# A change to a kernel

A Trainium2 kernel in Tile for eight cores. Each change is traced through the code before it is run; then its result is given, and at the end why.

## The inputs

From the reference program:

~~~python
D_MODEL = 2048
BATCH = 1
SEQ = 256
DEPTH = 1
D_MIX = D_MODEL
D_ATTN = D_MIX // 2
D_SSM = D_MIX - D_ATTN
HEAD_DIM = 128
N_HEADS = D_ATTN // HEAD_DIM
N_KV = 2
HEADS_PER_KV = N_HEADS // N_KV
D_KV = N_KV * HEAD_DIM
CMP_LEN = 32
CMP_STRIDE = 16
CMP_HIDDEN = HEAD_DIM
SEL_BLOCK = 64
N_SELECT = 16
WINDOW = 512
WIN_Q_BLOCK = 128
SEL_Q_BLOCK = 32
N_BUCKETS = 32
MAX_DISTANCE = 128
SSM_GROUP = 16
SSM_GROUPS = D_SSM // SSM_GROUP
SSM_STATE = 64
D_FF = 5632
EPS = 1e-6
N_IN = D_ATTN + 6 * D_KV + 3 * N_HEADS + D_SSM
NEG = -1e30
kernel_name = "hymba_nsa_s5_macaron_block"
~~~

The reference program's inputs, by name, type and shape, before any split over the cores:

~~~text
x: bfloat16 [1, 256, 2048]
ffn1_norm: bfloat16 [1, 2048]
ffn1_w1: bfloat16 [1, 2048, 5632]
ffn1_w3: bfloat16 [1, 2048, 5632]
ffn1_w2: bfloat16 [1, 5632, 2048]
mix_norm: bfloat16 [1, 2048]
w_in: bfloat16 [1, 2048, 3608]
cmp_pe_k: bfloat16 [1, 32, 128]
cmp_w1_k: bfloat16 [1, 4096, 128]
cmp_b1_k: bfloat16 [1, 128]
cmp_w2_k: bfloat16 [1, 128, 128]
cmp_pe_v: bfloat16 [1, 32, 128]
cmp_w1_v: bfloat16 [1, 4096, 128]
cmp_b1_v: bfloat16 [1, 128]
cmp_w2_v: bfloat16 [1, 128, 128]
rel_bias: bfloat16 [32, 8]
ssm_lam_re: bfloat16 [1, 64, 64]
ssm_lam_im: bfloat16 [1, 64, 64]
ssm_log_step: bfloat16 [1, 64]
ssm_b_re: bfloat16 [1, 64, 64, 16]
ssm_b_im: bfloat16 [1, 64, 64, 16]
ssm_c_re: bfloat16 [1, 64, 16, 64]
ssm_c_im: bfloat16 [1, 64, 16, 64]
ssm_d: bfloat16 [1, 1024]
glu_w: bfloat16 [1, 1024, 1024]
glu_b: bfloat16 [1, 1024]
w_out: bfloat16 [1, 2048, 2048]
ffn2_norm: bfloat16 [1, 2048]
ffn2_w1: bfloat16 [1, 2048, 5632]
ffn2_w3: bfloat16 [1, 2048, 5632]
ffn2_w2: bfloat16 [1, 5632, 2048]
final_norm: bfloat16 [2048]
~~~

## The kernel

This version passes the check below. Parts that the changes do not touch are left out, as marked.

~~~python
import math
LOG = []
import ml_dtypes
import numpy as np
import concourse.bass as bass
from concourse import mybir
BF = mybir.dt.bfloat16
HF = mybir.dt.float16
F32 = mybir.dt.float32
ACT = mybir.ActivationFunctionType
ALU = mybir.AluOpType
AX = mybir.AxisListType
MESH = ("core_a", "core_b", "hbm")
NH = 2
T = 256 // NH
EPS = 1e-6
PS = 2.0 ** -6
NEG = -1e30
MAGIC = 12582912.0
GC = math.sqrt(2.0 / math.pi)
L = 8
DEPTH = 3
DEPTH2 = 4
C = 32
Cn = C // NH
ORDER = ("D1B D2A D2B finA fssA fs2A finB aA fssB fs2B nA *14 bA nB n2A e1A e5A aB n2B e1B e6A bB e6B e2B e5B sA e2A c5A s2A peA c6A gtB s3A sB s2B dA c5B e3A gA s3B yA gtA qA g4A c6B y2A e4A kA g2A y4A tA hA h2A t2A dB h4A k2A e3B qB h3A t3A e4B pA p2A zA gB g4B z2A kB oA yB tB z3A y2B g2B k2B t2B y4B hB h2B *13 wA *4 w2A t3B pB p2B h4B w3A zB h3B TA z2B oB w4A z3B *10 w5A *42 wB NA w2B N2A U2A w3B w4B w5B E2A NB U0A U1A E0A X0A N2B U0B E1A U1B X1A U2B E0B X2A U5A E1B U5B X0B U3A X1B E5A X5A E2B E3A U4A E5B X3A F1A E4A X5B U4B E4B F2A U3B X4A X4B F3A E3B X2B X3B F1B TB R1A F4A RA F2B F3B O1A OA R1B F4B RB O2A O1B OB O2B")
def input_shard_spec():
    col3 = (None, None, MESH)
    return {
        "ffn1_w1": col3, "ffn1_w3": col3, "ffn1_w2": col3,
        "ffn2_w1": col3, "ffn2_w3": col3, "ffn2_w2": col3,
        "mix_norm": (None, MESH), "ffn2_norm": (None, MESH), "final_norm": (MESH,),
        "rel_bias": (None, MESH),
        "ssm_lam_re": (None, MESH, None), "ssm_lam_im": (None, MESH, None),
        "ssm_log_step": (None, MESH),
        "ssm_b_re": (None, MESH, None, None), "ssm_b_im": (None, MESH, None, None),
        "ssm_c_re": (None, MESH, None, None), "ssm_c_im": (None, MESH, None, None),
        "ssm_d": (None, MESH), "glu_w": col3, "glu_b": (None, MESH), "w_out": col3,
    }
def _buckets():
    d = np.arange(256)
    nf = np.maximum(d, 1).astype(np.float32)
    large = 16 + (np.log(nf / np.float32(16)) / np.float32(math.log(8.0)) * np.float32(16)).astype(np.int32)
    large = np.minimum(large, 31)
    return np.where(d < 16, d, large)
def _consts():
    idn = np.eye(128, dtype=np.float32)
    cst = np.zeros((128, 297), np.float32)
    cst[:, 0:128] = np.eye(128)[::-1]
    s = np.arange(128)
    cst[:, 128:256] = ((s[:, None] // 64) == ((s[None, :] % 32) // 16))
    cst[:, 256:265] = np.arange(9)[None]
    cst[:, 265:297] = 8.0 * np.arange(32)[None]
    oh = np.zeros((33, 512), np.float32)
    bk = _buckets()
    for k in range(512):
        dist = 255 - k
        oh[bk[dist] if dist >= 0 else 32, k] = 1.0
    b = ml_dtypes.bfloat16
    return idn.astype(b), cst.astype(b), oh.astype(b)
def kernel(tc, ins, outs):
    nc = tc.nc
    V, S, G, PE, Q = nc.vector, nc.scalar, nc.gpsimd, nc.tensor, nc.sync
    out = outs[0]
    id_np, cst_np, oh_np = _consts()
    id_d = nc.inline_tensor(id_np, "id_tab")
    cst_d = nc.inline_tensor(cst_np, "cst_tab")
    oh_d = nc.inline_tensor(oh_np, "oh_tab")
    pid = Q.partition_id()
    pG = pid // 4
    pj = pid % 4
    vP = V.partition_id()
    vG = vP // 4
    P = tc.tile_pool
    with P(name="w", bufs=1) as wp, P(name="a", bufs=1) as ap, P(name="tmp", bufs=1) as tp, \
            P(name="psA", bufs=4, space=bass.MemoryType.PSUM) as psA, \
            P(name="psB", bufs=3, space=bass.MemoryType.PSUM) as psB, \
            P(name="psW", bufs=1, space=bass.MemoryType.PSUM) as psW, \
            P(name="dr", bufs=1, space=bass.MemoryType.DRAM) as dp:
        def pa(shape, dt=F32, tag="A"):
            pool = psA if tag == "A" else psB
            return pool.tile(shape, dt, tag=tag, name="ps" + tag)
        hr = range(NH)
        rs = [ap.tile([128, 8, 256], HF, name=f"rs{h}") for h in hr]
        hg = [ap.tile([128, 8, 256], HF, name=f"hg{h}") for h in hr]
        ss1 = [ap.tile([128, 8, 1], F32, name=f"ss1_{h}") for h in hr]
        ss2 = [ap.tile([128, 8, 1], F32, name=f"ss2_{h}") for h in hr]
        ss3 = [ap.tile([128, 8, 1], F32, name=f"ss3_{h}") for h in hr]
        nbs = [(0, 7), (7, 8)]
        cpall = [ap.tile([128, 8, 2 * nbs[h][1]], F32, name=f"cpall{h}") for h in hr]
        hall = [[ap.tile([128, 8, 2 * T], HF, name=f"hall{h}_{g}") for g in range(3)] for h in hr]
        def part(h, g, n, dt=None):
            v = hall[h][g][:].rearrange("p r t -> p (r t)")[:, n * 8 * T:(n + 1) * 8 * T]
            if dt is not None:
                v = v.bitcast(dt)
            return v.rearrange("p (r t) -> p r t", r=8)
        def piece(h, i, split=False):
            if split and i // 2 == 1:
                return part(h, 1, i % 2)
            return hall[h][i // 2][:, :, (i % 2) * T:(i % 2) * T + T]
        kvall = [part(h, 1, 0) for h in hr]
        aall = [part(h, 1, 1) for h in hr]
        yall = [part(h, 2, 0, BF) for h in hr]
        sall = [part(h, 2, 1, BF) for h in hr]
        shared = []
        for grp in (hg, hall[0], hall[1], ss1, ss2, ss3, cpall):
            shared += [t[:] for t in grp]
        with tc.collective(replica_groups=[list(range(8))], shared_outs=shared, sems=19 * NH) as cc, \
                tc.manual_schedule():
            semi = [0]
            def send(dst, src, **kw):
                s = cc.sems[semi[0]]
                semi[0] += 1
                inc = cc.remote_dma_broadcast_einops(dst, src, remote_sem=s, **kw)
                cc.wait_inc(s, inc, acquire=[dst])
            def bcast(dst, src):
                f = " ".join("abc"[:len(src.shape) - 1])
                send(dst, src, repeat=f"R p {f} -> S p R {f}")
            def a2a(dst, src):
                send(dst, src, rearrange="R p S f -> S p R f")
            dmas = []
            def ld(o, i, depth=0, split=True):
                n = o.shape[1]
                if split and depth in (DEPTH, DEPTH2) and len(o.shape) == 3 and n % 2 == 0 and o.shape[2] > 100:
                    ld1(o[:, 0:n // 2, :], i[:, 0:n // 2, :], depth)
                    o, i = o[:, n // 2:n, :], i[:, n // 2:n, :]
                ld1(o, i, depth)
            def ld1(o, i, depth):
                d = Q.dma_start(out=o, in_=i)
                if depth < 0:
                    return
                if depth:
                    tc.add_manual_dep(d.ins, dmas[-depth].ins.name,
                                      mybir.DependencyInfo(mybir.DependencyClass.Sync, mybir.DependencyReason.DATA),
                                      reason="load queue depth")
                dmas.append(d)
            idb = ap.tile([128, 128], BF, name="idb")
            idf = ap.tile([128, 128], F32, name="idf")
            idh = ap.tile([128, 128], HF, name="idh")
            onesf = ap.tile([128, 128], F32, name="onesf")
            onesb = ap.tile([128, 1], BF, name="onesb")
            mhalf = ap.tile([128, 2], F32, name="mhalf")
            cst = ap.tile([128, 297], BF, name="cst")
            jb = cst[:, 0:128]
            xoT = ap.tile([128, 2, 256], F32, name="xoT")
            h1 = ap.tile([128, 2, 256], F32, name="h1")
            R1 = ap.tile([128, 256], F32, name="R1")
            hid1 = ap.tile([128, NH, 6, T], HF, name="hid1")
            wu = wp.tile([128, 16, 128], BF, name="wu")
            wkv = wp.tile([128, 16, 128], BF, name="wkv")
            wc = wp.tile([128, 16, 67], BF, name="wc")
            wq = wp.tile([128, 16, 128], BF, name="wq")
            ep_ctx = P(name="early", bufs=1)
            ep = ep_ctx.__enter__()
            xr = ep.tile([128, 2, 2048], BF, name="xr")
            g1r = ep.tile([16, 128], BF, name="g1r")
            b1b = ap.tile([128, 2], BF, name="b1b")
            cw2 = ap.tile([128, 2, 128], BF, name="cw2")
            gm = ap.tile([128, 2, 2], BF, name="gm")
            gfb = ap.tile([128, 256], BF, name="gfb")
            lam = ep.tile([128, 2, 4], BF, name="lam")
            lsb = ep.tile([128, 4], BF, name="lsb")
            bcz = ep.tile([128, 2, 4, 2, 16], BF, name="bcz")
            cl = ep.tile([128, 2, 2, 64], BF, name="cl")
            dcol = ap.tile([128, 2], BF, name="dcol")
            rb = ap.tile([33, 1], BF, name="rb")
            ohb = ep.tile([33, 512], BF, name="ohb")
            xo = ep.tile([128, 2, 256], BF, name="xo")
            V.memset(onesf[:], 1.0)
            V.memset(onesb[:], 1.0)
            G.memset(mhalf[:], -0.5)
            G.memset(bcz[:], 0.0)
            peT = ap.tile([64, 2, 32], BF, name="peT")
            per = ap.tile([32, 2, 32], BF, name="per")
            G.memset(peT[:], 0.0)
            G.memset(rb[:], NEG)
            xv = ins["x"][0].rearrange("(a p) c -> p a c", p=128)
            def w13_tile(sfx):
                return wp.tile([128, 16, 1408], BF, name="w13" + sfx, tag="w13")
            def w13_loads(w, n1, n3):
                v1 = ins[n1][0].rearrange("(j p) c -> p j c", p=128)
                v3 = ins[n3][0].rearrange("(j p) c -> p j c", p=128)
                res = [[], []]
                for kc in range(4):
                    ks = slice(kc * 4, kc * 4 + 4)
                    res[0].append([(w[:, ks, 0:384], v1[:, ks, 0:384]), (w[:, ks, 384:832], v3[:, ks, 0:448])])
                    res[1].append([(w[:, ks, 832:1152], v1[:, ks, 384:704]), (w[:, ks, 1152:1408], v3[:, ks, 448:704])])
                return res
            def wsl(w, k, i, b):
                c0 = 768 if i == 5 else (b * 384 + i * 128 if i < 3 else 896 + b * 256 + (i - 3) * 128)
                return w[:, k, c0:c0 + 128]
            W2ROW = (0, 128, 256, 448, 576, 384)
            def w2_tiles(sfx):
                return [wp.tile([128, 8, 256], BF, name=f"w2_{i}{sfx}", tag=f"w2_{i}") for i in range(6)]
            def w2_load(w2, nm, depth):
                v = ins[nm][0].rearrange("(r q) c -> q r c", q=704)
                for i in range(6):
                    n = 128 if i < 5 else 64
                    ld(w2[i][0:n, :, :], v[W2ROW[i]:W2ROW[i] + n, :, :], depth)
            w13 = w13_tile("x")
            l1 = w13_loads(w13, "ffn1_w1", "ffn1_w3")
            w2 = w2_tiles("x")
            def small(o, i):
                G.dma_start(out=o, in_=i)
            for a, nm in enumerate(("re", "im")):
                small(lam[:, a, :], ins["ssm_lam_" + nm][0].rearrange("(m two) p -> (two p) m", two=2))
            for two in range(2):
                sl = slice(64 * two, 64 * two + 64)
                small(lsb[sl, :], ins["ssm_log_step"][0].rearrange("(m two) -> two m", two=2)[two, :].partition_broadcast(64))
            for two in range(2):
                sl = slice(64 * two, 64 * two + 64)
                for a, nm in enumerate(("re", "im")):
                    small(bcz[sl, a, :, two, :], ins["ssm_b_" + nm][0].rearrange("(m two) p h -> two p m h", two=2)[two])
            small(rb[0:32, :], ins["rel_bias"][:, :])
            small(ohb[:], oh_d[:, :])
            small(dcol[:, 0:1], ins["ssm_d"].rearrange("o f -> f o"))
            small(dcol[:, 1:2], ins["glu_b"].rearrange("o f -> f o"))
            for a, nm in enumerate(("mix_norm", "ffn2_norm")):
                small(gm[:, a, :], ins[nm][0].rearrange("(m p) -> p m", p=128))
            for a, nm in enumerate(("k", "v")):
                small(b1b[:, a:a + 1], ins["cmp_b1_" + nm].rearrange("o f -> f o"))
            ld(idb[:], id_d[:, :])
            ld(g1r[:], ins["ffn1_norm"][0].rearrange("(j p) -> j p", p=128))
            ld(xr[:, :, 0:512], xv[:, :, 0:512])
            ld(xr[:, :, 512:1024], xv[:, :, 512:1024])
            ld(cst[:], cst_d[:, :])
# ... lines 227 to 251 left out
            def rstd_from(ssq, n):
                ms = tp.tile([128, n], F32, name="ms", tag="ms", bufs=2)
                V.tensor_scalar(ms[:], ssq, PS * PS / 2048.0, PS * PS * EPS, ALU.mult, ALU.add)
                r = tp.tile([128, n], F32, name="rs", tag="rs", bufs=2)
                G.tensor_tensor(r[:], ms[:], mhalf[:, 0:n], op=ALU.pow)
                return r
            def bcast_rows(r, n, R, c0):
                ps = pa([128, n * 128], F32)
                for i in range(n):
                    dg = tp.tile([128, 128], F32, name="dg", tag="dg", bufs=2)
                    V.tensor_scalar(dg[:], idf[:], r[:, i:i + 1], None, ALU.mult)
                    PE.matmul(ps[:, i * 128:(i + 1) * 128], onesf[:], dg[:], start=True, stop=True)
                S.copy(R[:, c0:c0 + n * 128], ps[:])
            def hid_a(psg, psu, Rg, Ru, n, w, pool=None, bufs=2):
                pool = pool or ep
                g_ = pool.tile([128, w], F32, name="g_", tag="g_", bufs=bufs)
                V.tensor_tensor(g_[0:n, 0:w], psg, Rg, op=ALU.mult)
                th = pool.tile([128, w], F32, name="th", tag="th", bufs=bufs)
                S.activation(th[0:n, 0:w], g_[0:n, 0:w], ACT.Tanh, scale=0.5)
                u_ = pool.tile([128, w], F32, name="u_", tag="u_", bufs=bufs)
                V.scalar_tensor_tensor(u_[0:n, 0:w], psu, PS, Ru, ALU.mult, ALU.mult)
                return g_, th, u_
            def hid_b(gu, dst, n, w):
                g_, th, u_ = gu
                V.scalar_tensor_tensor(g_[0:n, 0:w], th[0:n, 0:w], 1.0, g_[0:n, 0:w], ALU.add, ALU.mult)
                gv, uv = g_[0:n, 0:w], u_[0:n, 0:w]
                if w == 256:
                    gv, uv = gv.rearrange("p (h t) -> p h t", h=NH), uv.rearrange("p (h t) -> p h t", h=NH)
                V.tensor_tensor(dst, gv, uv, op=ALU.mult)
            def hid_evict(psg, psu, Rg, Ru, dst, n, w):
                hid_b(hid_a(psg, psu, Rg, Ru, n, w), dst, n, w)
# ... lines 283 to 286 left out
            g1 = ap.tile([128, 16], F32, name="g1")
            V.tensor_scalar(g1[:], g1ps[:], PS, None, ALU.mult)
            xT = ep.tile([128, 16, 256], HF, name="xT")
            def xtrans(c):
                for kq in (2 * c, 2 * c + 1):
                    ps = pa([128, 2, 256], BF)
                    for k in range(2):
                        for tt in range(2):
                            PE.transpose(ps[:, k, tt * 128:tt * 128 + 128], xr[:, tt, (kq * 2 + k) * 128:(kq * 2 + k + 1) * 128], idb[:])
                    if kq % 2 == 0 or c >= 2:
                        V.tensor_tensor(xT[:, kq * 2:kq * 2 + 2, :], ps[:],
                                        g1[:, kq * 2:kq * 2 + 2].unsqueeze(2).broadcast_to([128, 2, 256]), op=ALU.mult)
                    else:
                        for k in range(2):
                            S.activation(xT[:, kq * 2 + k, :], ps[:, k, :], ACT.Copy, scale=g1[:, kq * 2 + k:kq * 2 + k + 1])
            sq0 = tp.tile([128, 2], F32, name="sq0")
            R0 = R1
            def xstats():
                for tt in range(2):
                    junk = ep.tile([128, 2048], BF, name="junk", tag="jk")
                    S.activation(junk[:], xr[:, tt, :], ACT.Square, accum_out=sq0[:, tt:tt + 1])
                return rstd_from(sq0[:], 2)
            def up1(accs, tiles, ks, korder=True):
                def mm(k, a_, i):
                    for b in range(2 if i < 5 else 1):
                        PE.matmul(a_[:, b * 256:(b + 1) * 256], wsl(w13, k, i, b), xT[:, k, :],
                                  start=(k == 0 and b == 0), stop=(k == 15 and (b == 1 or i == 5)))
# ... lines 314 to 321 left out
            def hid1_evict(a_, i):
                if i < 5:
                    hid_evict(a_[:, 0:256], a_[:, 256:512], R0[:], R0[:], hid1[:, :, i, :], 128, 256)
                else:
                    hid_evict(a_[64:128, 0:256], a_[0:64, 0:256], R0[64:128, :], R0[0:64, :], hid1[0:64, :, 5, :], 64, 256)
            dcf = ap.tile([128, 2], F32, name="dcf")
            H = ap.tile([128, 384], BF, name="H")
            cmask = ap.tile([128, 15], F32, name="cmask")
            A = ap.tile([128, 2, 9, 4], F32, name="Apow")
            Gn = ap.tile([128, 2, 9, 128], BF, name="Gn")
            ET = ap.tile([128, 2, 8, 128], BF, name="ET")
            Kd = ap.tile([128, 8, 128], BF, name="Kd")
            cosR = ap.tile([128, NH, 4, Cn], F32, name="cosR")
            sO = ap.tile([128, 2, NH, 4, Cn], F32, name="sO")
            rho = ap.tile([128, 2, 4, Cn], F32, name="rho")
            gmf = ap.tile([128, 2, 2], F32, name="gmf")
            D_ = {}
            def cpow_g():
                cpow, Cm = D_["g"]
                for q0 in (0, 3, 6):
                    cpow(G, Gn, q0, q0 + 3, Cm, 3, "b", True)
                    yield
            def prep():
                def t4(name, n=4):
                    return ep.tile([128, n], F32, name=name)
                lamf = ep.tile([128, 2, 4], F32, name="lamf")
# ... lines 348 to 354 left out
                magn = ep.tile([128, 9, 4], F32, name="magn")
# ... lines 356 to 360 left out
                vv = ep.tile([128, 41, 4], F32, name="vv")
                V.tensor_tensor(vv[:], thn[:].unsqueeze(1).broadcast_to([128, 41, 4]), mult, op=ALU.mult)
                trig = ep.tile([128, 3, 41, 4], F32, name="trig")
                rnd = ep.tile([128, 41, 4], F32, name="rnd")
                for a, (sc, of) in enumerate(((1.0, 0.0), (1.0, 0.25), (0.5, 0.0))):
                    va = ep.tile([128, 41, 4], F32, name="va", tag="va", bufs=2)
# ... lines 367 to 395 left out
                Bb = ep.tile([128, 2, 4, 32], F32, name="Bb")
                bt = ep.tile([128, 4, 32], F32, name="bt")
# ... lines 398 to 403 left out
                Bbb = ep.tile([128, 2, 128], BF, name="Bbb")
                V.tensor_copy(Bbb[:], Bb[:].rearrange("p a m x -> p a (m x)"))
                yield
                Cm = ep.tile([128, 2, 4, 32], F32, name="Cm")
# ... lines 408 to 411 left out
                Cn2 = ep.tile([128, 4, 32], F32, name="Cn2")
                V.tensor_scalar(Cn2[:], Cm[:, 1], -1.0, None, ALU.mult)
                En = ep.tile([128, 2, 8, 128], BF, name="En", tag="jk")
                def cpow(E, dst, n0, n, X, nch, tg, conj=False):
                    for q0 in range(n0, n, nch):
# ... lines 417 to 422 left out
                        t1 = ep.tile(shp, F32, name="t1", tag="cp1" + tg)
                        t2 = ep.tile(shp, F32, name="t2", tag="cp2" + tg)
# ... lines 425 to 466 left out
            def prep_bias():
                ps = pa([1, 512], F32)
                PE.matmul(ps[:], rb[:], ohb[:], start=True, stop=True)
                wv = ep.tile([1, 512], BF, name="wv")
                S.copy(wv[:], ps[:])
                wvd = dp.tile([1, 512], BF, name="wvd")
# ... lines 473 to 490 left out
            def send_hg(h, hres, gidx):
                c0 = h * T
                hgs = tp.tile([128, 2, T], HF, name="hgs", tag="hgs", bufs=2)
                V.tensor_tensor(hgs[:], hres[:, :, c0:c0 + T], gmf[:, gidx, :].unsqueeze(2).broadcast_to([128, 2, T]), op=ALU.mult)
                bcast(hg[h][:], hgs[:].rearrange("p m t -> p (m t)"))
            def ss_sq(h, hres):
                c0 = h * T
                sq = tp.tile([128, 2, T], BF, name="sq", tag="sq", bufs=2)
                S.activation(sq[:], hres[:, :, c0:c0 + T], ACT.Square)
                return sq
            def send_ss(h, sq, ssdst):
                ps = pa([128, 1], F32, "B")
                for mt in range(2):
                    PE.matmul(ps[:], sq[:, mt, :], onesb[:], start=(mt == 0), stop=(mt == 1))
                sv = tp.tile([128, 1], F32, name="sv", tag="sv", bufs=2)
                V.tensor_scalar(sv[:], ps[:], PS * PS / 2048.0, PS * PS * EPS / 8.0, ALU.mult, ALU.add)
                bcast(ssdst[:], sv[:])
            def rstd_recv(ssall):
                s = tp.tile([128, 1], F32, name="ssum", tag="ssum", bufs=2)
                V.tensor_reduce(s[:], ssall[:].rearrange("p r f -> p (r f)"), axis=AX.X, op=ALU.add)
                r = tp.tile([128, 1], F32, name="rs1", tag="rs1", bufs=2)
                G.tensor_tensor(r[:], s[:], mhalf[:, 0:1], op=ALU.pow)
                return r
            def rstd_rows(r, h, R):
                ps = pa([128, 128], F32, "B")
                PE.matmul(ps[:], r[:, 0:1].broadcast_to([128, 128]), idf[:], start=True, stop=True)
                S.copy(R[:, h * T:h * T + T], ps[:])
            D = [{}, {}]
            def hid_send(h, i, n):
                dst = piece(h, i, True) if n == 1 else hall[h][i // 2][:]
                bcast(dst, hid1[:, h, i:i + n, :].rearrange("p i t -> p (i t)"))
            def dn(h, rows):
                if 0 in rows:
                    D[h]["dacc"] = pa([128, 2, T], F32, "B")
                for i in rows:
                    kp = 128 if i < 5 else 64
                    src = piece(h, i, True)
                    for r in range(8):
                        for mt in range(2):
                            PE.matmul(D[h]["dacc"][:, mt, :], w2[i][0:kp, r, mt * 128:mt * 128 + 128], src[0:kp, r, :],
                                      start=(i == 0 and r == 0 and mt == 0), stop=(i == 5 and r == 7 and mt == 1))
            def fin1(h):
                sl = slice(h * T, h * T + T)
                V.scalar_tensor_tensor(h1[:, :, sl], D[h]["dacc"][:], 0.25 / PS, xoT[:, :, sl], ALU.mult, ALU.add)
                send_hg(h, h1, 0)
            def run(g, n=1):
                for _ in range(n):
                    next(g)
# ... lines 539 to 588 left out
            cw = lp.tile([64, 32, 128], BF, name="cw", tag="cw")
            glw = lp.tile([128, 8, 128], BF, name="glw")
            wo = lp.tile([128, 16, 256], BF, name="wo", tag="wo")
            U4 = lp.tile([128, 4, 256], BF, name="U4")
            G.memset(U4[:], 0.0)
            kcz = lp.tile([64, 2, 256], HF, name="kcz")
# ... lines 595 to 616 left out
            pec = lp.tile([128, 2], F32, name="pec")
            def s_pe(h):
                ps = pa([128, 2], F32, "B")
                for l in range(32):
                    PE.matmul(ps[:], cw[:, l, :], peT[:, :, l], start=(l == 0), stop=(l == 31))
                V.tensor_copy(pec[:], ps[:])
            uT = lp.tile([128, 256], BF, name="uT")
            qT = lp.tile([128, 256], HF, name="qT")
            glg = lp.tile([128, 256], F32, name="glg")
            Zs = lp.tile([128, 2, 4], F32, name="Zs")
            Xs = lp.tile([128, 2, 4, 32], BF, name="Xs")
            kvo = lp.tile([128, 4, 256], HF, name="kvo")
            vtok = lp.tile([128, 2, 2, 128], HF, name="vtok")
            kcT = lp.tile([128, 15], HF, name="kcT")
            hcv = lp.tile([128, 2, 15], HF, name="hcv")
            h2 = lp.tile([128, 2, 256], F32, name="h2")
            R2 = R1
            def gelu_a(src, n, w):
                q_ = lp.tile([128, T], F32, name="gq", tag="gq", bufs=3)[:, 0:w]
                V.scalar_tensor_tensor(q_[0:n, :], src, GC * 0.044715, src, ALU.mult, ALU.mult)
                V.scalar_tensor_tensor(q_[0:n, :], q_[0:n, :], GC, src, ALU.add, ALU.mult)
                S.activation(q_[0:n, :], q_[0:n, :], ACT.Tanh)
                return q_
            def gelu_b(q_, src, dst, n):
                V.scalar_tensor_tensor(dst, q_[0:n, :], 1.0, src, ALU.add, ALU.mult)
            SL = [slice(0, T), slice(T, 2 * T)]
            def proj(h, w, M):
                ps = pa([128, T], F32)
                for k in range(16):
                    PE.matmul(ps[0:M, :], w[:, k, 0:M], hg[h][:, k // 2, (k % 2) * 128:(k % 2) * 128 + 128], start=(k == 0), stop=(k == 15))
                return ps
            def s_a(h):
                D[h]["pu"] = proj(h, wu, 128)
            def s_b(h):
                D[h]["pc"] = proj(h, wc, 67)
            def s_d(h):
                D[h]["pk"] = proj(h, wkv, 128)
            def s_q(h):
                D[h]["pq"] = proj(h, wq, 128)
            def s_n(h):
                D[h]["r"] = rstd_recv(ss1[h])
            def s_n2(h):
                rstd_rows(D[h]["r"], h, R1)
            def s_e1(h):
                sl, pu = SL[h], D[h]["pu"]
                V.tensor_tensor(uT[:, sl], pu[:], R1[:, sl], op=ALU.mult)
            def s_e5(h):
                sl = SL[h]
                for m in range(4):
                    msl = slice(32 * m, 32 * m + 32)
                    if m < 2:
                        V.tensor_copy(U4[msl, m, sl], uT[msl, sl])
                    else:
                        S.copy(U4[msl, m, sl], uT[msl, sl])
            def s_e2(h):
                sl, pc = SL[h], D[h]["pc"]
                V.tensor_tensor(kcz[0:32, 0, sl], pc[0:32, :], R1[0:32, sl], op=ALU.mult)
                V.tensor_tensor(kcz[32:64, 1, sl], pc[32:64, :], R1[32:64, sl], op=ALU.mult)
            def s_e6(h):
                sl, pc = SL[h], D[h]["pc"]
                V.tensor_tensor(glg[64:67, sl], pc[64:67, :], R1[64:67, sl], op=ALU.mult)
            def s_e3(h):
                kvs = lp.tile([128, T], HF, name="kvs", tag="kvs", bufs=2)
                V.tensor_tensor(kvs[:], D[h]["pk"][:], R1[:, SL[h]], op=ALU.mult)
                bcast(kvall[h], kvs[:])
            def s_e4(h):
                V.scalar_tensor_tensor(qT[:, SL[h]], D[h]["pq"][:], 128.0 ** -0.5, R1[:, SL[h]], ALU.mult, ALU.mult)
            def s_s(h):
                sl = SL[h]
                sps = pa([128, 2, 4, Cn], F32, "B")
                first = True
                for a in range(2):
                    for i in range(L):
                        for m in range(4):
                            PE.matmul(sps[:, a, m, :], ET[:, a, L - 1 - i, :], U4[:, m, sl].rearrange("p (j i) -> p j i", i=L)[:, :, i],
                                      start=first, stop=(a == 1 and m == 3 and i == L - 1))
                            first = False
                D[h]["sps"] = sps
            def s_s2(h):
                j0, sps = h * Cn, D[h]["sps"]
                tA = tp.tile([128, 2, 4 * Cn], F32, name="tA", tag="tA", bufs=2)
                tB = tp.tile([128, 2, 4 * Cn], F32, name="tB", tag="tB", bufs=2)
                sv_ = sps[:].rearrange("p a m j -> p a (m j)")
                cb = cosR[:, h].rearrange("p m j -> p (m j)").unsqueeze(1).broadcast_to([128, 2, 4 * Cn])
                s0 = sO[:, 0, h].rearrange("p m j -> p (m j)").unsqueeze(1).broadcast_to([128, 2, 4 * Cn])
                V.tensor_tensor(tA[:], sv_, cb, op=ALU.mult)
                V.tensor_tensor(tB[:], sv_, s0, op=ALU.mult)
                V.tensor_tensor(tA[:, 0], tA[:, 0], tB[:, 1], op=ALU.add)
                V.tensor_tensor(tA[:, 1], tA[:, 1], tB[:, 0], op=ALU.subtract)
                t4_ = tA[:].rearrange("p a (m j) -> p a m j", m=4)
                if h > 0:
                    tC = tp.tile([128, 2, 4], F32, name="tC", tag="tC")
                    V.tensor_tensor(tC[:], Zs[:], rho[:, :, :, 1], op=ALU.mult)
                    V.tensor_tensor(t4_[:, :, :, 0], t4_[:, :, :, 0], tC[:], op=ALU.add)
                D[h]["tA"], D[h]["tB"] = tA, tB
            def s_s3(h):
                j0, tA, tB = h * Cn, D[h]["tA"], D[h]["tB"]
                cb = cosR[:, h].rearrange("p m j -> p (m j)").unsqueeze(1).broadcast_to([128, 2, 4 * Cn])
                zt = tp.tile([128, 2, 4 * Cn], F32, name="zt", tag="zt", bufs=2)
                V.tensor_tensor_scan(zt[:].rearrange("p a f -> p (a f)"), rho[:].rearrange("p a m j -> p (a m j)"),
                                     tA[:].rearrange("p a f -> p (a f)"), 0.0, ALU.mult, ALU.add)
                if h == 0:
                    V.tensor_copy(Zs[:], zt[:].rearrange("p a (m j) -> p a m j", m=4)[:, :, :, Cn - 1])
                V.tensor_tensor(tA[:], zt[:], cb, op=ALU.mult)
                V.tensor_tensor(tB[:], zt[:], sO[:, :, h].rearrange("p a m j -> p a (m j)"), op=ALU.mult)
                for a in range(2):
                    V.tensor_tensor(Xs[:, a, :, j0:j0 + Cn], tA[:, a].rearrange("p (m j) -> p m j", m=4),
                                    tB[:, 1 - a].rearrange("p (m j) -> p m j", m=4), op=ALU.add)
            def s_c5(h):
                n0, nb = nbs[h]
                cps = pa([128, 2, nb], F32)
                for l in range(32):
                    q0 = 16 * n0 + l
                    PE.matmul(cps[:], cw[:, l, :], kcz[:, :, q0:q0 + 16 * (nb - 1) + 1:16], start=(l == 0), stop=(l == 31))
                D[h]["cps"] = cps
            def s_c6(h):
                nb, cps = nbs[h][1], D[h]["cps"]
                cpv = tp.tile([128, 2, nb], F32, name="cpv", tag="cpv", bufs=2)
                V.tensor_tensor(cpv[:], cps[:], pec[:].unsqueeze(2).broadcast_to([128, 2, nb]), op=ALU.add)
                bcast(cpall[h][:], cpv[:].rearrange("p a n -> p (a n)"))
# ... lines 737 to 750 left out
            def s_y2(h):
                yps = D[h]["yps"]
                ys = tp.tile([128, T], BF, name="ys", tag="ys", bufs=2)
                yf = lp.tile([128, T], F32, name="yf", tag="yf", bufs=2)
                S.copy(yf[:], yps[:].rearrange("p j i -> p (j i)"))
                D[h]["ys"], D[h]["yf"] = ys, yf
                D[h]["yq"] = gelu_a(yf[:], 128, T)
            def s_y4(h):
                ys = D[h]["ys"]
                gelu_b(D[h]["yq"], D[h]["yf"][:], ys[:], 128)
                bcast(yall[h], ys[:])
            def s_k(h):
                sl = SL[h]
                V.tensor_copy(kvo[:, :, sl], kvall[h][:, bass.ds(vG * 4, 4), :])
            def s_k2(h):
                sl = SL[h]
                psv = pa([128, 2, 128], HF, "B")
                for b in range(2):
                    PE.transpose(psv[:, b, :], kvo[:, 2 * b + 1, sl], idh[:])
                S.copy(vtok[:, :, h, :], psv[:])
            def s_gt(h):
                sl = SL[h]
                psg = pa([128, 3], F32, "B")
                PE.transpose(psg[:], glg[64:67, sl], idf[64:67, 64:67])
                gt = tp.tile([128, 3], F32, name="gt", tag="gt", bufs=2)
                S.activation(gt[:], psg[:], ACT.Tanh, scale=0.5)
                V.tensor_scalar(gt[:], gt[:], 0.5, 0.5, ALU.mult, ALU.add)
                D[h]["gt"] = gt
            def s_t(h):
                sl, ns = SL[h], 128 * (h + 1)
                sp2 = pa([128, 2, 256], F32, "B")
                hb_ = H[:, 128 - 128 * h:128 - 128 * h + ns]
                PE.matmul(sp2[:, :, 0:ns], jb, hb_.unsqueeze(1).broadcast_to([128, 2, ns]), start=True, stop=False)
                for b in range(2):
                    PE.matmul(sp2[:, b, 0:ns], qT[:, sl], kvo[:, 2 * b, 0:ns], start=False, stop=(b == 1))
                D[h]["sp2"] = sp2
            def s_t2(h):
                ns, sp2, gt = 128 * (h + 1), D[h]["sp2"], D[h]["gt"]
                mx = tp.tile([128, 2], F32, name="mx", tag="mx", bufs=2)
                V.tensor_reduce(mx[:], sp2[:, :, 0:ns], axis=AX.X, op=ALU.max, negate=True)
                sm = tp.tile([128, 2], F32, name="sm", tag="sm", bufs=2)
                pb = lp.tile([128, 2, 256], HF, name="pb", tag="pb", bufs=2)
                for b in range(2):
                    S.activation(pb[:, b, 0:ns], sp2[:, b, 0:ns], ACT.Exp, bias=mx[:, b:b + 1], accum_out=sm[:, b:b + 1])
                D[h]["pb"], D[h]["sm"] = pb, sm
            def s_t3(h):
                sm, gt = D[h]["sm"], D[h]["gt"]
                V.tensor_scalar(sm[:], sm[:], 1e-30, None, ALU.max)
                V.reciprocal(sm[:], sm[:])
                dgs = lp.tile([128, 2, 128], HF, name="dgs", tag="dgs", bufs=2)
                for b in range(2):
                    V.tensor_scalar(dgs[:, b, :], idh[:], sm[:, b:b + 1], gt[:, 1 + b:2 + b], ALU.mult, ALU.mult)
                D[h]["dgs"] = dgs
            def s_p(h):
                pb, dgs = D[h]["pb"], D[h]["dgs"]
                pst = pa([128, 2, 2, 128], F32, "B")
                for b in range(2):
                    for s_ in range(h + 1):
                        PE.matmul(pst[:, b, s_, :], pb[:, b, s_ * 128:s_ * 128 + 128], dgs[:, b, :],
                                  start=(b == 0 and s_ == 0), stop=(b == 1 and s_ == h))
                D[h]["pst"] = pst
            def s_p2(h):
                pst = D[h]["pst"]
                pT = lp.tile([128, 2, 2, 128], HF, name="pT", tag="pT", bufs=2)
                S.copy(pT[:, :, 0:h + 1, :], pst[:, :, 0:h + 1, :])
                D[h]["pT"] = pT
            def s_g(h):
                n0, nb = nbs[h]
                hs_ = tp.tile([128, 2, nb], F32, name="chs", tag="chs", bufs=2)
                hsum = tp.tile([128, 2 * nb], F32, name="hsum", tag="hsum", bufs=2)
                V.tensor_reduce(hsum[:], cpall[h][:, bass.ds(vG * 4, 4), :].rearrange("p r f -> p f r"), axis=AX.X, op=ALU.add)
                V.tensor_tensor(hs_[:], hsum[:].rearrange("p (a n) -> p a n", a=2), b1b[:].unsqueeze(2).broadcast_to([128, 2, nb]), op=ALU.add)
                D[h]["hs"] = hs_
                D[h]["gq"] = gelu_a(hs_[:].rearrange("p a n -> p (a n)"), 128, 2 * nb)
            def s_g4(h):
                n0, nb = nbs[h]
                V.scalar_tensor_tensor(hcv[:, :, n0:n0 + nb], D[h]["gq"].rearrange("p (a n) -> p a n", a=2), 1.0, D[h]["hs"][:], ALU.add, ALU.mult)
            def s_g2(h):
                n0, nb = nbs[h]
                nn = n0 + nb
                psk = pa([128, nb], F32)
                PE.matmul(psk[:], cw2[:, 0, :], hcv[:, 0, n0:n0 + nb], start=True, stop=True)
                V.tensor_scalar(kcT[:, n0:n0 + nb], psk[:], 0.5, None, ALU.mult)
                psv2 = pa([15, 128], F32)
                PE.matmul(psv2[0:nn, :], hcv[:, 1, 0:nn], cw2[:, 1, :], start=True, stop=True)
                vcb = lp.tile([15, 128], HF, name="vcb", tag="vcb", bufs=2)
                V.tensor_scalar(vcb[0:nn, :], psv2[0:nn, :], 0.5, None, ALU.mult)
                D[h]["vcb"] = vcb
            def s_h(h):
                sl, nn = SL[h], sum(nbs[h])
                psc = pa([128, 15], F32, "B")
                o_ = 159 - 128 * h
                PE.matmul(psc[:, 0:nn], jb, H[:, o_:o_ + 16 * (nn - 1) + 1:16], start=True, stop=False)
                PE.matmul(psc[:, 0:nn], qT[:, sl], kcT[:, 0:nn], start=False, stop=True)
                D[h]["psc"] = psc
            def s_h2(h):
                nn, psc, gt = sum(nbs[h]), D[h]["psc"], D[h]["gt"]
                mxc = tp.tile([128, 1], F32, name="mxc", tag="mxc", bufs=2)
                V.tensor_reduce(mxc[:], psc[:, 0:nn], axis=AX.X, op=ALU.max, negate=True)
                smc = tp.tile([128, 1], F32, name="smc", tag="smc", bufs=2)
                sc_ = tp.tile([128, 15], F32, name="sc_", tag="sc_", bufs=2)
                pcb = tp.tile([128, 15], HF, name="pcb", tag="pcb", bufs=2)
                D[h]["smc"], D[h]["sc"], D[h]["pcb"] = smc, sc_, pcb
                if h == 0:
                    S.activation(sc_[:, 0:nn], psc[:, 0:nn], ACT.Exp, bias=mxc[:])
                else:
                    S.activation(sc_[:, 0:nn], psc[:, 0:nn], ACT.Exp, bias=mxc[:], accum_out=smc[:])
            def s_h4(h):
                nn, gt, smc, sc_, pcb = sum(nbs[h]), D[h]["gt"], D[h]["smc"], D[h]["sc"], D[h]["pcb"]
                if h == 0:
                    V.tensor_tensor(sc_[:, 0:nn], sc_[:, 0:nn], cmask[:, 0:nn], op=ALU.mult)
                    V.tensor_reduce(smc[:], sc_[:, 0:nn], axis=AX.X, op=ALU.add)
                V.tensor_scalar(smc[:], smc[:], 1e-30, None, ALU.max)
                V.reciprocal(smc[:], smc[:])
                V.tensor_scalar(pcb[:, 0:nn], sc_[:, 0:nn], smc[:], gt[:, 0:1], ALU.mult, ALU.mult)
            def s_h3(h):
                nn, pcb = sum(nbs[h]), D[h]["pcb"]
                pstc = pa([15, 128], HF, "B")
                PE.transpose(pstc[0:nn, :], pcb[:, 0:nn], idh[:])
                pcT = tp.tile([15, 128], HF, name="pcT", tag="pcT", bufs=2)
                S.copy(pcT[0:nn, :], pstc[0:nn, :])
                D[h]["pcT"] = pcT
            def s_o(h):
                nn, vcb, pcT, pT = sum(nbs[h]), D[h]["vcb"], D[h]["pcT"], D[h]["pT"]
                aps = pa([128, T], F32)
                first = True
                for b in range(2):
                    for s_ in range(h + 1):
                        PE.matmul(aps[:], vtok[:, b, s_, :], pT[:, b, s_, :], start=first, stop=False)
                        first = False
                PE.matmul(aps[:], vcb[0:nn, :], pcT[0:nn, :], start=False, stop=True)
                asb = lp.tile([128, T], HF, name="asb", tag="asb", bufs=2)
                S.activation(asb[:], aps[:], ACT.Copy, scale=4.0)
                bcast(aall[h], asb[:])
            def s_z(h):
                zps = pa([128, T], F32)
                for r in range(8):
                    PE.matmul(zps[:], glw[:, r, :], yall[h][:, r, :], start=(r == 0), stop=(r == 7))
                D[h]["zps"] = zps
            def s_z2(h):
                zps, ys = D[h]["zps"], D[h]["ys"]
                zt2 = tp.tile([128, T], F32, name="zt2", tag="zt2", bufs=2)
                S.activation(zt2[:], zps[:], ACT.Tanh, bias=dcf[:, 1:2], scale=0.25)
                D[h]["zt2"] = zt2
            def s_z3(h):
                ssb = lp.tile([128, T], BF, name="ssb", tag="ssb", bufs=2)
                V.scalar_tensor_tensor(ssb[:], D[h]["zt2"][:], 1.0, D[h]["ys"][:], ALU.add, ALU.mult)
                bcast(sall[h], ssb[:])
            def wo_mm(h, src, k0, first):
                for k in range(8):
                    for mt in range(2):
                        PE.matmul(D[h]["wacc"][:, mt, :], wo[:, k0 + k, mt * 128:(mt + 1) * 128], src[:, k, :],
                                  start=(first and k == 0 and mt == 0), stop=(not first and k == 7 and mt == 1))
            def s_w(h):
                D[h]["wacc"] = pa([128, 2, T], F32)
                wo_mm(h, aall[h], 0, True)
            def s_w2(h):
                wo_mm(h, sall[h], 8, False)
            def s_w3(h):
                V.scalar_tensor_tensor(h2[:, :, SL[h]], D[h]["wacc"][:], 0.25, h1[:, :, SL[h]], ALU.mult, ALU.add)
                send_hg(h, h2, 1)
            def s_w4(h):
                D[h]["sq"] = ss_sq(h, h2)
            def s_w5(h):
                send_ss(h, D[h]["sq"], ss2[h])
            h2t = lp.tile([128, 2, 256], F32, name="h2t")
            def f_n(h):
                D[h]["r"] = rstd_recv(ss2[h])
            def f_t(h):
                ps = pa([128, 2, 128], F32, "B")
                for mt in range(2):
                    PE.transpose(ps[:, mt, :], h2[:, mt, SL[h]], idf[:])
                S.copy(h2t[:, h, :], ps[:].rearrange("p a b -> p (a b)"))
            def f_u(h, i):
                a_ = D[h]["u%d" % i] = pa([128, 2, T], F32)
                for b in range(2 if i < 5 else 1):
                    for k in range(16):
                        PE.matmul(a_[:, b, :], wsl(w13n, k, i, b), hg[h][:, k // 2, (k % 2) * 128:(k % 2) * 128 + 128],
                                  start=(k == 0 and b == 0), stop=(k == 15 and (b == 1 or i == 5)))
            hid2 = [hid1[:, h] for h in hr]
            def f_e(h, i):
                a_, sl = D[h]["u%d" % i], SL[h]
                Rs = R2[:, sl]
                if i < 5:
                    D[h]["gu%d" % i] = hid_a(a_[:, 0, :], a_[:, 1, :], Rs, Rs, 128, T, lp, 4)
                else:
                    D[h]["gu%d" % i] = hid_a(a_[64:128, 0, :], a_[0:64, 0, :], Rs[64:128, :], Rs[0:64, :], 64, T, lp, 4)
            def f_x(h, i):
                n = 128 if i < 5 else 64
                hid_b(D[h]["gu%d" % i], hid2[h][0:n, i, :], n, T)
                D[h].setdefault("hdone", set()).add(i)
                if i ^ 1 in D[h]["hdone"]:
                    i0 = i - i % 2
                    bcast(hall[h][i // 2][:], hid2[h][:, i0:i0 + 2, :].rearrange("p i t -> p (i t)"))
            def f_d(h, g):
                if g == 0:
                    D[h]["facc"] = [pa([128, 256], F32, "B")] if h == 0 else [pa([128, 128], F32, "B"), pa([128, 128], F32, "A")]
                for q in range(len(D[h]["facc"])):
                    f_mm(h, (2 * g, 2 * g + 1), q)
            def f_mm(h, blocks, q):
                acc = D[h]["facc"][q]
                n = acc.shape[1]
                for i in blocks:
                    kp = 128 if i < 5 else 64
                    for r in range(8):
                        PE.matmul(acc[:], piece(h, i)[0:kp, r, :], w2n[i][0:kp, r, q * n:q * n + n],
                                  start=(i == 0 and r == 0), stop=(i == 5 and r == 7))
            fdst = [hg[h][:].rearrange("p r c -> p (r c)") for h in hr]
            def f_r(h, q):
                cs = slice(128 * q, 128 * q + 128)
                ps = D[h]["facc"][0][:, cs] if h == 0 else D[h]["facc"][q][:]
                if q == 0:
                    D[h]["s3"] = tp.tile([128, 2], F32, name="s3", tag="s3", bufs=2)
                    D[h]["sv3"] = tp.tile([128, 1], F32, name="sv3", tag="sv3", bufs=2)
                    D[h]["fs"] = lp.tile([128, 2, 128], HF, name="fs", tag="fs", bufs=2)
# ... lines 966 to 968 left out
                jk = tp.tile([128, 128], F32, name="jk", tag="jk2", bufs=2)
# ... lines 970 to 978 left out
            def f_o1(h):
                D[h]["r3"] = rstd_recv(ss3[h])
            def f_o(h):
                r = D[h]["r3"]
                ov = lp.tile([128, 8, 256], BF, name="osb", tag="cw" if h else "wo")
                osl = out[0, h * 128:(h + 1) * 128, :]
                iv = fdst[h].rearrange("p (q r c) -> p r q c", q=2, r=8)
                ow = ov[:].rearrange("p r (q c) -> p r q c", q=2)
                S.activation(ow[:, 6:8], iv[:, 6:8], ACT.Copy, scale=r[:, 0:1])
                V.tensor_scalar(ow[:, 0:3], iv[:, 0:3], r[:, 0:1], None, ALU.mult)
                Q.dma_start(out=osl[:, 0:768], in_=ov[:, 0:3, :].rearrange("p r c -> p (r c)"))
                D[h]["ov"] = (ov, ow, iv, osl)
            def f_o2(h):
                r = D[h]["r3"]
                ov, ow, iv, osl = D[h]["ov"]
                V.tensor_scalar(ow[:, 3:6], iv[:, 3:6], r[:, 0:1], None, ALU.mult)
                S.dma_start(out=osl[:, 768:2048], in_=ov[:, 3:8, :].rearrange("p r c -> p (r c)"))
# ... lines 996 to 1006 left out
            warm_ps = psW.tile([128, 128], F32, name="warm_ps")
            def warm(n):
                for _ in range(n):
                    PE.matmul(warm_ps[:], idb[:], idb[:], start=True, stop=True)
            for st in ORDER.split():
                if st[0] == "*":
                    warm(int(st[1:]))
# ... lines 1014 to 1019 left out
~~~

## The check

Each version is built for the chip and then run in the instruction-level simulator with its race detector on. The run must end, and the outputs must be finite and agree with the reference within bounds. A version can fail by a data race, a semaphore race, a deadlock, NaN or inf, wrong values, a read of memory that it has not written, or a refusal by the build. The simulator fills memory that was never written with NaN and refuses most reads of bytes that still belong to an earlier tile. Tile gives a tile its slot at its first write; tiles of one tag take their slots in the order in which the code first writes them, while other ready work may be reordered; a deadlock over slots is found when the kernel is built.

## Change 1, to the kernel above

~~~diff
--- before.py
+++ after.py
@@ -23,7 +23,7 @@
 DEPTH2 = 4
 C = 32
 Cn = C // NH
-ORDER = ("D1B D2A D2B finA fssA fs2A finB aA fssB fs2B nA *14 bA nB n2A e1A e5A aB n2B e1B e6A bB e6B e2B e5B sA e2A c5A s2A peA c6A gtB s3A sB s2B dA c5B e3A gA s3B yA gtA qA g4A c6B y2A e4A kA g2A y4A tA hA h2A t2A dB h4A k2A e3B qB h3A t3A e4B pA p2A zA gB g4B z2A kB oA yB tB z3A y2B g2B k2B t2B y4B hB h2B *13 wA *4 w2A t3B pB p2B h4B w3A zB h3B TA z2B oB w4A z3B *10 w5A *42 wB NA w2B N2A U2A w3B w4B w5B E2A NB U0A U1A E0A X0A N2B U0B E1A U1B X1A U2B E0B X2A U5A E1B U5B X0B U3A X1B E5A X5A E2B E3A U4A E5B X3A F1A E4A X5B U4B E4B F2A U3B X4A X4B F3A E3B X2B X3B F1B TB R1A F4A RA F2B F3B O1A OA R1B F4B RB O2A O1B OB O2B")
+ORDER = ("D1B D2A D2B finA fssA fs2A finB aA fssB fs2B nA *14 bA nB n2A e1A e5A aB n2B e1B e6A bB e6B e2B e5B sA e2A c5A s2A peA c6A gtB s3A sB s2B dA c5B e3A gA s3B yA gtA qA g4A c6B y2A e4A kA g2A y4A tA hA h2A t2A dB e3B qB h3A t3A e4B h4A k2A pA p2A zA gB g4B z2A kB oA yB tB z3A y2B g2B k2B t2B y4B hB h2B *13 wA *4 w2A t3B pB p2B h4B w3A zB h3B TA z2B oB w4A z3B *10 w5A *42 wB NA w2B N2A U2A w3B w4B w5B E2A NB U0A U1A E0A X0A N2B U0B E1A U1B X1A U2B E0B X2A U5A E1B U5B X0B U3A X1B E5A X5A E2B E3A U4A E5B X3A F1A E4A X5B U4B E4B F2A U3B X4A X4B F3A E3B X2B X3B F1B TB R1A F4A RA F2B F3B O1A OA R1B F4B RB O2A O1B OB O2B")
 def input_shard_spec():
     col3 = (None, None, MESH)
     return {
~~~

### Trace

1. The diff has one hunk, the string ORDER. Before: "t2A dB h4A k2A e3B qB h3A t3A e4B pA p2A". After: "t2A dB e3B qB h3A t3A e4B h4A k2A pA p2A". Tokens h4A and k2A move five places later, past e3B, qB, h3A, t3A and e4B. Touched for half 0:
 - h4A: tiles `sc_`, `smc`, `pcb`, plus `cmask` and `gt`.
 - k2A: a psB tile `psv`, reading `kvo` and `idh`, writing `vtok`.
 No body, shape, tag, semaphore count or pool changes.

2. Dispatch. The tail of the ORDER loop is left out, but names such as `s_h3(h)` and tokens such as `h3A` pair up, with A as half 0 and `nbs[0] = (0, 7)`. The block is under `tc.manual_schedule()`, and the bodies are traced in string order.

3. k2A, psB slots. `psv = pa([128, 2, 128], HF, "B")` draws from psB, three slots. First writes of tag B around here, old order: `sp2` (tA), `psc` (hA), `psv` (k2A), `pstc` (h3A), `pst` (pA). New order: `sp2`, `psc`, `pstc`, `psv`, `pst`. Could a slot now wait on something later?
 - `pstc` takes the place after `psc`, where `psv` stood, and that slot's former tile, `psg` (gtA) at the latest, has its last reader earlier in ORDER.
 - `psv` needs a slot that `psc` or `sp2` held. The last readers of `sp2` are the `V.tensor_reduce` and the two Exp activations in t2A, which are earlier.
 - `pst` needs the other of these two; `psc` is last read in h2A, earlier.
 Each release precedes the need, so no cycle arises here.

4. k2A, data. It reads `kvo[:, 2 * b + 1, sl]`, written by `V.tensor_copy(kvo[:, :, sl], ...)` in kA, several tokens earlier. It writes `vtok[:, :, 0, :]`, whose first reader is oA: `PE.matmul(aps[:], vtok[:, b, s_, :], pT[:, b, s_, :], ...)`. The new order still has k2A before pA, p2A, zA and oA. This move is harmless.

5. e3B, qB, t3A and e4B now precede h4A.
 - e3B reads `pk` of half 1 and R1.
 - qB fills a psA tile.
 - t3A reads `sm` (written by `accum_out` in t2A) and `gt` (gtA), and writes `dgs`.
 - e4B reads `pq` and R1.
 None of them reads `sc_`, `smc` or `pcb`.

6. h3A now precedes h4A. Who writes what h3A reads? Its lines are `nn, pcb = sum(nbs[h]), D[h]["pcb"]` and `PE.transpose(pstc[0:nn, :], pcb[:, 0:nn], idh[:])`. With h = 0, nn = 7, so the transpose reads seven columns of `pcb` on 128 partitions.
 The Python name exists: h2A executes `pcb = tp.tile([128, 15], HF, name="pcb", tag="pcb", bufs=2)` and stores it in `D[h]["pcb"]`. No KeyError stops the trace.
 Does h2A write the bytes? Its only outputs are `mxc` (reduce) and, in the h == 0 branch, `sc_[:, 0:nn]` from the Exp. `pcb` is only created there.

7. The sole write of `pcb` in the printed code is the last line of s_h4: `V.tensor_scalar(pcb[:, 0:nn], sc_[:, 0:nn], smc[:], gt[:, 0:1], ALU.mult, ALU.mult)`. In the new order that line is traced after h3A. Could dependency tracking turn it round? Dependencies come from the access history in traced order, so the earlier read and later write form a write-after-read, holding h4A behind h3A and never the reverse. Half 0 is also the first user of tag `pcb`; half 1 gets its tile only in h2B, so no earlier `pcb` contents lie there either. At the read the tile has had no first write, hence no slot given by one.

8. Downstream of that read: `S.copy(pcT[0:nn, :], pstc[0:nn, :])`, then oA uses `pcT[0:nn, :]` with `vcb` into `aps`, and `asb` is broadcast. A NaN would travel this way, but the faulting read comes earlier than any such spread.

9. Half 1 keeps the right sequence: h2B, then h4B, then h3B. The `smc`/`sc_` tags have two buffers, and h2B follows the moved h4A, so nothing further breaks there.

10. Weighing. The k2A half of the move is sound. The h4A half puts the only writer of `pcb` for half 0 after its only reader, on every schedule. The PE transpose in h3A reads a tile that has never been written, which is met before any NaN could reach an output and before any value comparison. A build-time complaint over the missing slot, or a NaN report, is a weaker alternative name for the same fault. The forecast is a read of unwritten memory.

Verdict before the run: it reads memory that it has not written, or goes out of bounds (chance of passing: 2 in 100).

### Result

The version produced NaN or inf.

~~~text
concourse.bass_interp.WorkerFailure: Worker process crashed during simulation: 1 (exit code 1), 2 (exit code 1), 4 (exit code 1), 5 (exit code 1), 6 (exit code 1), 7 (exit code 1), 8 (exit code 1)
Worker 1 raised bass_rust.NonfiniteError: psB_1729 has 896 nan elements, 100%
(The other workers' errors are in this exception's `raised`, and on stderr.)
~~~

## Trying a fix

Steps 6 and 7 found it: worker 1's psB_1729, with 896 NaN elements, fits pstc[0:7, :] in h3A, 7 x 128. The ORDER line must put h4A before h3A; directly before it keeps its delay past e3B and qB, and k2A's whole move.

~~~diff
--- before.py
+++ after.py
@@ -24,5 +24,5 @@
 C = 32
 Cn = C // NH
-ORDER = ("D1B D2A D2B finA fssA fs2A finB aA fssB fs2B nA *14 bA nB n2A e1A e5A aB n2B e1B e6A bB e6B e2B e5B sA e2A c5A s2A peA c6A gtB s3A sB s2B dA c5B e3A gA s3B yA gtA qA g4A c6B y2A e4A kA g2A y4A tA hA h2A t2A dB e3B qB h3A t3A e4B h4A k2A pA p2A zA gB g4B z2A kB oA yB tB z3A y2B g2B k2B t2B y4B hB h2B *13 wA *4 w2A t3B pB p2B h4B w3A zB h3B TA z2B oB w4A z3B *10 w5A *42 wB NA w2B N2A U2A w3B w4B w5B E2A NB U0A U1A E0A X0A N2B U0B E1A U1B X1A U2B E0B X2A U5A E1B U5B X0B U3A X1B E5A X5A E2B E3A U4A E5B X3A F1A E4A X5B U4B E4B F2A U3B X4A X4B F3A E3B X2B X3B F1B TB R1A F4A RA F2B F3B O1A OA R1B F4B RB O2A O1B OB O2B")
+ORDER = ("D1B D2A D2B finA fssA fs2A finB aA fssB fs2B nA *14 bA nB n2A e1A e5A aB n2B e1B e6A bB e6B e2B e5B sA e2A c5A s2A peA c6A gtB s3A sB s2B dA c5B e3A gA s3B yA gtA qA g4A c6B y2A e4A kA g2A y4A tA hA h2A t2A dB e3B qB h4A h3A t3A e4B k2A pA p2A zA gB g4B z2A kB oA yB tB z3A y2B g2B k2B t2B y4B hB h2B *13 wA *4 w2A t3B pB p2B h4B w3A zB h3B TA z2B oB w4A z3B *10 w5A *42 wB NA w2B N2A U2A w3B w4B w5B E2A NB U0A U1A E0A X0A N2B U0B E1A U1B X1A U2B E0B X2A U5A E1B U5B X0B U3A X1B E5A X5A E2B E3A U4A E5B X3A F1A E4A X5B U4B E4B F2A U3B X4A X4B F3A E3B X2B X3B F1B TB R1A F4A RA F2B F3B O1A OA R1B F4B RB O2A O1B OB O2B")
 def input_shard_spec():
     col3 = (None, None, MESH)
~~~

h4A now writes seven columns of pcb before the transpose in h3A reads them, and its inputs come from h2A and gtA. The psB sequence sp2, psc, pstc, psv, pst still finds released slots, and k2A still precedes oA. No send or semaphore count changes, and both halves have h4 before h3. The remaining risk is a second fault hidden by the NaN, which looks small. Chance of passing: 95 in 100.

The patched version passed the check.

The run confirms that h4A ahead of h3A removes the NaN, with k2A left where the change put it; the patched version was not run on a chip. The patch cures the fault and gives up h4A's delay past h3A, t3A and e4B. Moving h3A behind h4A instead, still before oA, would keep the delay past t3A and e4B; that order was not run. "its inputs come from h2A and gtA" is incomplete: h4A also reads `cmask`.

## Why change 1 failed

The deciding rule is that a read must be traced after its writer, because dependencies follow the traced order; that is how Tile tracks them, the order of the two tokens comes from the code, and the NaN fill comes from the check. Before the change, `h4A` stood ahead of `h3A` in ORDER, so the transpose waited for the write of `pcb`.

A chip would be harmed as well: PE would transpose stale SBUF bytes, `pcT` would carry them into oA, and what h4A writes later would reach no reader. This follows from the code; not run.

The trace in hindsight. The cause was reached; the way it would be reported was not. Steps 6 and 7 decided it.

Step 10 is false where it calls "a NaN report" a "weaker alternative name": the simulator let the read pass and raised a NonfiniteError. The read that step 8 calls faulting raised nothing itself; the message names a psB tile, the output of the transpose.

The result also rules out the build-time complaint over the missing slot that step 10 held possible: the build accepted the version and the simulator ran it. Step 2 rested on the left-out tail of the ORDER loop, and said so. The patched version passed with k2A still in its moved place, which bears out the conclusion of step 3 and step 4.

To carry over. When tokens of an order string move, list each tile that a moved body writes or reads and check that every read still comes after the write it needs; creating the tile earlier, as h2A does with `pcb`, is not a write.
